# Residual block: three kinds of gated attention heads and a linear recurrence

A Trainium2 kernel in raw Bass, and a series of changes to it. Each change is traced through the code, then its result is given.

The sync engine streams weight units into the two buffers of `wraw`. The scalar engine writes each unit's rounded high part into a ring of three slots, or into `WAXH` for a unit without a slot, and the vector engine writes the remainder as the low part, so that the tensor engine multiplies with high and low parts into PSUM. After a first normalisation the program runs two groups of attention heads, merges them into a residual, runs a gated recurrence in four groups of three tiles, and then runs a third group of heads. Accumulations are evacuated by the scalar engine, the vector engine or both, and the gpsimd queue carries bias rows, residual spills and stores. Counting semaphores order the engines, among them `w_loaded`, `w_hi` and `w_lo` for the weights, `gemm_steps` for the tensor engine's progress, and `mx_ready`, `exp_done`, `pt_hi`, `pt_lo` and `o_done` for the heads.

## The inputs

The reference program's inputs, by name, type and shape:

~~~text
x: float32 [1, 512, 1024]
norm_gain: float32 [1, 1024]
w_in: float32 [1, 1024, 5544]
b_merge: float32 [1, 2, 1024]
rel_bias: float32 [1, 8, 513]
w_branch_a: float32 [1, 512, 1024]
w_branch_b: float32 [1, 512, 1024]
w_out: float32 [1, 1024, 1024]
final_norm_gain: float32 [1024]
norm_g_2: float32 [2, 1024]
final_g_2: float32 [1024]
lru_w_in_2: float32 [1, 1024, 3072]
lru_conv_w_2: float32 [1, 4, 1536]
lru_conv_b_2: float32 [1, 1536]
lru_wa_2: float32 [1, 12, 128, 128]
lru_ba_2: float32 [1, 1536]
lru_wx_2: float32 [1, 12, 128, 128]
lru_bx_2: float32 [1, 1536]
lru_a_param_2: float32 [1, 1536]
lru_w_out_2: float32 [1, 1536, 1024]
fox_w_in_2: float32 [1, 1024, 4112]
fox_b_f_2: float32 [1, 16]
fox_w_out_2: float32 [1, 1024, 1024]
~~~

## The kernel

This version passes the check below. Parts that the changes do not touch are left out, as marked.

~~~python
from contextlib import ExitStack
import numpy as np
S, D, P = 512, 1024, 128
KD = D // P
TB = S // P
HD = 64
CH = 64
TOPK = min(256, S // 4)
LRU_T = 12
LRU_G = 3
A_PAIRS, B_PAIRS, F_PAIRS = 4, 4, 8
PAIR_B0 = A_PAIRS
PAIR_F0 = A_PAIRS + B_PAIRS
PAIRS = A_PAIRS + B_PAIRS + F_PAIRS
EPS = 1e-6
BIG = 1e30
NOT_ADMITTED, TAKEN = -1e38, -3e38
EXT = 5 * P
RAW, RING = 2, 3
VEC = {}
_at = 0
for _name, _n in (("gain1", KD), ("final1", KD), ("gain2", KD), ("gain3", KD), ("final2", KD),
# ... lines 23 to 26 left out
NVEC = _at
CON = {"ident": 0, "rot_b": 128, "rot_i": 256, "tri": 384, "half": 512, "upto": 640}
NCON = 640 + S
# ... lines 30 to 48 left out
    def acc(name, blocks):
        accs.append((name, blocks))
    def whole(name):
        u = unit(name)
        acc(name, [(u, k) for k in range(KD)])
# ... lines 54 to 89 left out
        def ri(j):
            acc(("r", LRU_G * g + j), [(w, 2 * j)])
            acc(("i", LRU_G * g + j), [(w, 2 * j + 1)])
# ... lines 93 to 142 left out
PLAN = make_plan()
def build_program(nc, xT, vecs, rel_ext, b_f, consts, rope, wstream, outT):
# ... lines 145 to 147 left out
    ALU = mybir.AluOpType
    ACT = mybir.ActivationFunctionType
    AX = mybir.AxisListType.X
    units, widths, blocks_of = PLAN["units"], PLAN["widths"], PLAN["blocks"]
    acc_done, unit_free, number = PLAN["acc_done"], PLAN["unit_free"], PLAN["number"]
    NU = len(units)
# ... lines 154 to 164 left out
    BIAS_W = P * TB
    rows_dram = nc.dram_tensor("ext_bias_rows", (8, P, EXT), f32, kind="Internal").ap()
    res_dram = nc.dram_tensor("res_spill", (P, KD, S), f32, kind="Internal").ap()
    OFF = [0, P, 3 * P, 6 * P]
    NP = 10 * P
    S_PARTS = [(3,), (0, 2), (1,)]
    S_BANK = [0, 1, 0]
    S_COL = {3: 0, 0: 0, 2: P, 1: 0}
    M_COL = {3: 0, 0: 1, 2: 2, 1: 3}
    T_PARTS = [(0,), (1, 3), (2,)]
    T_BANK = [0, 1, 0]
    T_OFF = {0: 0, 1: 4 * P, 3: 7 * P, 2: 8 * P}
    WK = [0, 0, 2 * P, 5 * P, 9 * P]
    ctx = ExitStack()
    with ctx:
        def sb(name, shape, dt):
            return ctx.enter_context(nc.sbuf_tensor(name, shape, dt))
        def sem(name):
            return ctx.enter_context(nc.semaphore(name))
        XH = sb("xn_hi", [P, KD, S], f32r)
        XL = sb("xn_lo", [P, KD, S], f32r)
# ... lines 186 to 189 left out
        PTH = sb("probT_hi", [P, NP], f32r)
        PTL = sb("probT_lo", [P, NP], f32r)
# ... lines 192 to 215 left out
        def zone(first_kib, spec):
            with ExitStack() as z:
                if first_kib:
                    z.enter_context(nc.sbuf_tensor(f"below_{spec[0][0]}", [P, first_kib * 256], f32))
                return [z.enter_context(nc.sbuf_tensor(*x)) for x in spec]
# ... lines 221 to 227 left out
        VH, VL = zone(43, [("va_hi", [P, TB, S], f32r), ("va_lo", [P, TB, S], f32r)])
        YAH, YAL = zone(59, [("ya_hi", [P, 4, S], f32r), ("ya_lo", [P, 4, S], f32r)])
        GA, = zone(75, [("gate_a", [P, KD, S], f32)])
        XT, = zone(59, [("x_in", [P, KD, S], f32)])
        YBH, YBL = zone(43, [("yb_hi", [P, 4, S], f32r), ("yb_lo", [P, 4, S], f32r)])
        MGH, MGL = zone(0, [("merged_hi", [P, KD, S], f32r), ("merged_lo", [P, KD, S], f32r)])
        RES, = zone(75, [("res", [P, KD, S], f32)])
        YLH, YLL = zone(0, [("yl_hi", [P, LRU_T, S], f32r), ("yl_lo", [P, LRU_T, S], f32r)])
        LA, LX, LV, WAXH, WAXL = zone(48, [
# ... lines 237 to 239 left out
        VFH, VFL, YFH, YFL, CQ, CK = zone(16, [
# ... lines 241 to 244 left out
        GB = tmp[:, 2:4, :]
        pj = [ctx.enter_context(nc.psum_tensor(f"acc{i}", [P, S], f32)) for i in range(2)]
        sbank = [ctx.enter_context(nc.psum_tensor(f"scores{i}", [P, S], f32)) for i in range(2)]
        tbank = [ctx.enter_context(nc.psum_tensor(f"probT{i}", [P, S], f32)) for i in range(2)]
        obank = [ctx.enter_context(nc.psum_tensor(f"out{i}", [P, S], f32)) for i in range(2)]
# ... lines 250 to 316 left out
        def bank_of(name):
            return pj[number[name] % 2]
        def freed(name):
            return acc_free[number[name] % 2], number[name] // 2 + 1
        def cparts(negative, j):
            at = (3 * negative + j) * S // 2
            return prob[0:16, :, :].rearrange("h a b -> h (a b)")[:, at:at + S // 2].bitcast(bf16)
        @block.sync
        def _(sp):
            for i in range(4):
                sp.dma_start(XT[:, 2 * i:2 * i + 2, :], xT[:, 2 * i:2 * i + 2, :]).then_inc(x_loaded[i], 16)
            for u in range(NU):
                if u >= RAW:
                    sp.wait_ge(w_lo, u - RAW + 1)
                sp.dma_start(wraw[:, u % RAW, 0:widths[u]], wstream[u, :, 0:widths[u]])\
                  .then_inc(w_loaded[u % RAW], 16)
                if u == RAW - 1:
                    for dst, src in ((wk[:, 0:NCON], consts), (ROPE[:, :, :], rope),
                                     (bfb[:, :], b_f.to_broadcast([P, 16]))):
                        sp.dma_start(dst, src).then_inc(const_loaded, 16)
        @block.gpsimd
        def _(pool):
            pool.dma_start(rows_dram, bass.AP(rel_ext.tensor, 0, [[EXT, 8], [0, P], [1, EXT]])).then_inc(ext_written, 16)
            pool.wait_ge(ext_written, 16)
            for h in range(2 * A_PAIRS):
                if h >= 2:
                    pool.wait_ge(mx_ready, 3 * (h - 1))
                pool.dma_start(bias[:, h % 2, :], bass.AP(rows_dram.tensor, P * EXT * h + P - 1, [[EXT - 1, P], [1, S]]))\
                    .then_inc(bias_loaded[h % 2], 16)
                pool.wait_ge(bias_loaded[h % 2], 16 * (h // 2 + 1))
                pool.memset(bias[0:CH, h % 2, S - CH:S], -BIG).then_inc(bias_ready, 1)
            for t in range(KD):
                pool.wait_ge(mg_sum, t + 1)
                pool.dma_start(RES[:, t, :], xT[:, t, :]).then_inc(res_loaded[t], 16)
            for t in range(KD):
                pool.wait_ge(*freed(("lo", t)))
                pool.dma_start(res_dram[:, t, :], RES[:, t, :]).then_inc(res_spilled, 16)
            pool.wait_ge(xn_lo, 3 * KD)
            pool.wait_ge(res_spilled, 16 * KD)
            pool.memset(CQ[:, :, :], 1.0).then_inc(cum_ones, 1)
            pool.memset(CK[:, :, :], 1.0).then_inc(cum_ones, 1)
            pool.wait_ge(cum_ones, 2)
            pool.wait_ge(cum_split, 1)
            for g in range(4):
                for j in range(3):
                    pool.dma_start(CQ[32 * g + 3 + j:32 * g + 4 + j, :, :], cparts(0, j)[4 * g:4 * g + 4, :])\
                        .then_inc(cum_moved, 16)
                    pool.dma_start(CK[32 * g + j:32 * g + 1 + j, :, :], cparts(1, j)[4 * g:4 * g + 4, :])\
                        .then_inc(cum_moved, 16)
            pool.wait_ge(o_done, 2 * PAIRS)
            pool.dma_start(RES2[:, :, :], res_dram).then_inc(res_back, 16)
            pool.wait_ge(res_back, 16)
            for t in range(KD):
                pool.wait_ge(out_ready, t + 1)
                pool.dma_start(outT[:, t, :], RES2[:, t, :]).then_inc(out_stored, 16)
            pool.wait_ge(out_stored, 16 * KD)
        @block.tensor
        def _(pe):
# ... lines 375 to 383 left out
            def weights(u, b):
                if slot[u] is None:
                    return WAXH[:, b * P:b * P + P], WAXL[:, b * P:b * P + P]
                return whi[:, slot[u], b * P:b * P + P], wlo[:, slot[u], b * P:b * P + P]
            def close(name, i, last):
                u = blocks_of[name][i][0]
                if PLAN["last_use"][u] == (PLAN["order"][name], i) or i == len(blocks_of[name]) - 1:
                    last.then_inc(gemm_steps, 1)
            def gemm(name, rhs_hi, rhs_lo, first=0, end=None, ready=None):
                blocks = blocks_of[name]
# ... lines 394 to 424 left out
            def small_values(name, n, xbase=None):
# ... lines 426 to 430 left out
                for t in range(TB):
                    ts = slice(t * P, t * P + P)
                    o = bank_of(name)[:, t * n:t * n + n]
                    for k in range(KD):
# ... lines 435 to 437 left out
                        last = mm(o, XL[:, k, ts], wh, start=False, stop=k == KD - 1)
                last.then_inc(gemm_steps, 1)
            def rotate(name, rot, src):
                open_bank(name)
# ... lines 442 to 444 left out
            def sum_squares(name, src, count):
                open_bank(name)
                pe.wait_ge(sq_used, count)
                mm(bank_of(name)[:, :], ones[:, :], src, start=True, stop=True).then_inc(gemm_steps, 1)
            def scores(n, part):
                pair, r0 = n // 2, HD * (n % 2)
                rows = slice(r0, r0 + HD)
                if part == 0 and n % 2 == 0:
# ... lines 453 to 459 left out
                    if pair == PAIR_B0:
                        pe.wait_ge(consts_ready, 2)
                    if pair == PAIR_F0:
                        pe.wait_ge(cum_moved, 24 * 16)
# ... lines 464 to 467 left out
                for qb in S_PARTS[part]:
# ... lines 469 to 479 left out
                    elif pair >= PAIR_F0:
# ... lines 481 to 483 left out
                        last = mm(o[:, w - P:w], idbig[:, :], tri[:, :], start=False, stop=True)
                last.then_inc(s_done, 1)
            def transposes(n, part):
                if part == 0:
# ... lines 488 to 491 left out
                for kb in T_PARTS[part]:
                    for qb in range(kb, TB):
# ... lines 494 to 496 left out
                        col += P
                last.then_inc(t_done, 1)
            def outputs(n):
                pair = n // 2
                if n >= 2:
                    pe.wait_ge(o_taken, n - 1)
                for part in range(3):
                    pe.wait_ge(pt_lo, 3 * n + part + 1)
                    for kb in T_PARTS[part]:
# ... lines 506 to 514 left out
                        last = three(obank[n % 2][:, kb * P:S], vh, vl, PTH[:, ps], PTL[:, ps],
                                     kb == 0, kb == 2)
                last.then_inc(o_done, 1)
            def attention(n0, n1, fills, tail):
                for n in range(n0, n1 + 1):
                    names = fills[n] if n < n1 else tail
# ... lines 521 to 533 left out
                    if n > n0:
                        outputs(n - 1)
            pe.wait_ge(ones_ready, 1)
            sum_squares(("ssq", 0), sq[:, 0, :], KD - 1)
            values(("va", 0))
            small_values(("vbiw", 0), 72)
            pe.wait_ge(consts_ready, 1)
            for name in (("ik", 0), ("iq", 0), ("iq", 1), ("kb", 0)):
                gemm(name, XH, XL)
# ... lines 543 to 598 left out
            for kb in range(TB):
                last = mm(bank_of(("cum", 0))[0:16, kb * P:S], sp[:, 5, kb * 16:kb * 16 + 16],
                          upto[:, 0:S - kb * P], start=kb == 0, stop=kb == TB - 1)
            last.then_inc(gemm_steps, 1)
            values(("vf", 1))
            gemm(("q", PAIR_F0), XH, XL)
# ... lines 605 to 621 left out
        def vcol(tensor, name, i):
            return tensor[:, VEC[name] + i:VEC[name] + i + 1]
        def values_of(name):
            if name[0] == "va":
                return VH, VL, slice(0, S)
            return VFH, VFL, slice(name[1] * S, name[1] * S + S)
        def gated(n):
            pair = n // 2
            rows = slice(HD * (n % 2), HD * (n % 2) + HD)
            if pair < PAIR_B0:
                return rows, YAH[:, pair, :], YAL[:, pair, :]
            if pair < PAIR_F0:
                return rows, YBH[:, pair - PAIR_B0, :], YBL[:, pair - PAIR_B0, :]
            return rows, YFH[:, pair - PAIR_F0, :], YFL[:, pair - PAIR_F0, :]
        class Refill:
            def __init__(self, split):
                self.next, self.split = 0, split
            def need(self, name):
                for u, _ in blocks_of[name]:
                    self.upto(u)
            def upto(self, u):
                while self.next <= u:
                    self.split(self.next)
                    self.next += 1
            def after(self, name):
                while self.next < NU and unit_free.get(before.get(self.next), 0) <= acc_done[name]:
                    self.split(self.next)
                    self.next += 1
        @block.scalar
        def _(act):
            act.dma_start(vec[:, :], vecs).then_inc(vec_loaded, 16)
            A = act.activation
            def split(u):
                act.wait_ge(w_loaded[u % RAW], 16 * (u // RAW + 1))
                if u in before:
                    act.wait_ge(gemm_steps, unit_free[before[u]])
                dst = WAXH[:, :] if slot[u] is None else whi[:, slot[u], 0:widths[u]]
                A(dst, wraw[:, u % RAW, 0:widths[u]], ACT.Copy).then_inc(w_hi, 1)
            refill = Refill(split)
            def evacuate(name):
                kind, i = name
                refill.need(name)
                act.wait_ge(gemm_steps, acc_done[name])
                if kind not in ("va", "vf"):
                    ps = bank_of(name)
                if kind in ("va", "vf"):
                    vh, _, cols = values_of(name)
                    for t in range(TB):
                        A(vh[:, t, cols], tok[t][:, :], ACT.Copy).then_inc(v_hi, 1)
                elif kind == "vbiw":
                    src = ps[:, 0:72 * TB].rearrange("p (t n) -> p t n", n=72)[:, :, 0:HD]
                    A(VBH[:, :, 0:HD], src, ACT.Copy)
                    A(VBH[:, :, HD:P], src, ACT.Copy).then_inc(acc_act, 1)
                elif name in rope_number:
                    A(KH[:, 0, :], ps[:, :], ACT.Copy).then_inc(acc_act, 1)
                elif kind in ("q", "k"):
                    A((QH if kind == "q" else KH)[:, i % 2, :], ps[:, :], ACT.Copy,
                      scale=HD ** -0.5 if kind == "q" else 1.0).then_inc(acc_act, 1)
                elif kind in ("g", "gl"):
                    if kind == "g" and i >= 2:
                        act.wait_ge(o_taken, 2 * i - 2)
                    if kind == "gl" and i >= 2:
                        act.wait_ge(yl_f32, i - 1)
                    A(sg[:, i % 2, :], ps[:, :], ACT.Tanh, scale=0.5).then_inc(acc_act, 1)
                elif kind == "za":
                    A(GA[:, i, :], ps[:, :], ACT.Tanh, scale=0.5, bias=vcol(hvec, "bma", i))\
                        .then_inc(freed(name)[0], 1)
                elif kind == "zb":
                    if i == 0:
                        act.wait_ge(rope_lo, 8)
                    if i >= 2:
                        act.wait_ge(mg_sum, i - 1)
                    A(GB[:, i % 2, :], ps[:, :], ACT.Tanh, scale=0.5, bias=vcol(hvec, "bmb", i))\
                        .then_inc(freed(name)[0], 1)
                elif kind == "xb":
                    if i >= 2:
                        act.wait_ge(xc_ready, i - 1)
                    A(prob[:, i % 2, 3:3 + S], ps[:, :], ACT.Copy).then_inc(freed(name)[0], 1)
                elif kind in ("r", "i"):
                    if kind == "r" and i >= 1:
                        act.wait_ge(mult_sq, i)
                    A(tmp[:, 0 if kind == "r" else 1, :], ps[:, :], ACT.Tanh, scale=0.5,
                      bias=vcol(hvec, "ba" if kind == "r" else "bx", i)).then_inc(freed(name)[0], 1)
                refill.after(name)
            def rotated(name):
# ... lines 707 to 710 left out
            def exps(n, part):
                act.wait_ge(mx_ready, 3 * n + part + 1)
                for qb in S_PARTS[part]:
# ... lines 714 to 717 left out
                    last = A(p, src, ACT.Exp, bias=nmx[:, n % 2, c:c + 1],
                             accum_out=rs[:, n % 2, c:c + 1])
                last.then_inc(exp_done, 1)
            def transposed(n, part):
                act.wait_ge(t_done, 3 * n + part + 1)
                w = sum(S - kb * P for kb in T_PARTS[part])
                c = T_OFF[T_PARTS[part][0]]
                A(PTH[:, c:c + w], tbank[T_BANK[part]][:, 0:w], ACT.Copy).then_inc(pt_hi, 1)
            def y_parts(n):
                if n % 2 == 1:
                    act.wait_ge(o_taken, n + 1)
                    A(gated(n)[1], yt[:, (n // 2) % 2, :], ACT.Copy).then_inc(y_hi, 1)
            def attention(n0, n1, fills, tail):
                for n in range(n0, n1 + 1):
                    names = fills[n] if n < n1 else tail
                    if names and names[0][0] != "q_rot":
                        refill.need(names[0])
                    for part in range(3):
                        if n > n0:
                            transposed(n - 1, part)
                        if n < n1:
                            exps(n, part)
                        if part == 0 and n >= n0 + 2:
                            y_parts(n - 2)
                    for name in names:
                        if name[0] == "q_rot":
                            rotated(("q", name[1]))
                            refill.after(name)
                        else:
                            evacuate(name)
                y_parts(n1 - 1)
            squares = [0]
            def square(src, t, scale=1.0, into=None):
                if t == 0:
                    A(sq[:, into or 0, :], src, ACT.Square, scale=scale).then_inc(sq_ready, 1)
                else:
                    k = squares[0]
                    A(yt[:, k % 2, :], src, ACT.Square, scale=scale).then_inc(sq_ready, 1)
                    squares[0] += 1
            def normalised(r):
                for t in range(KD):
                    act.wait_ge(xn_f32, KD * r + t + 1)
                    A(XH[:, t, :], tmp[:, 2 + t % 2, :], ACT.Copy).then_inc(xn_hi, 1)
            for t in range(KD):
                if t % 2 == 0:
                    act.wait_ge(x_loaded[t // 2], 16)
                if t >= 3:
                    act.wait_ge(sq_used, t - 2)
                square(XT[:, t, :], t)
            refill.upto(RAW - 1)
            act.wait_ge(var_ready, 1)
            A(rstd[:, 0, :], tmp[:, 3, :], ACT.Sqrt).then_inc(root_ready, 1)
            normalised(0)
            evacuate(("va", 0))
            evacuate(("vbiw", 0))
            for name in (("ik", 0), ("iq", 0), ("iq", 1), ("kb", 0)):
                evacuate(name)
                rotated(name)
            for m in range(24):
                act.wait_ge(index_done, m + 1)
                if m >= 2:
                    act.wait_ge(index_sum, m - 1)
                w = P * (m // 8 + 2)
                A(prob[:, m % 2, 0:w], tok[m % 4][:, 0:w], ACT.Relu).then_inc(index_relu, 1)
            act.wait_ge(consts_ready, 1)
            for t in range(KD):
                evacuate(("za", t))
            evacuate(("q", 0))
            evacuate(("k", 0))
            act.wait_ge(ls_arg, 1)
            A(sp[:, 1, 0:LRU_T], sp[:, 1, 0:LRU_T], ACT.Exp).then_inc(ls_exp, 1)
            attention(0, 2 * PAIR_F0, slots_of_heads(0, PAIR_F0), [("zb", 0), ("zb", 1)])
            def merged(t):
                act.wait_ge(mg_sum, t + 1)
                A(MGH[:, t, :], yt[:, t % 2, :], ACT.Copy, scale=0.5).then_inc(mg_hi, 1)
# ... lines 793 to 798 left out
            def residual_squares(kind, used, finals=False):
                for t in range(KD):
# ... lines 801 to 803 left out
                    if finals:
                        if t > 1:
                            act.wait_ge(sq_used, used + 2 * (t - 1))
                        if t == 0:
                            A(sq[:, 0, :], src, ACT.Square).then_inc(sq_ready, 1)
                            A(sq[:, 1, :], src, ACT.Square, scale=vcol(vec, "final1", t)).then_inc(sq_ready, 1)
                        else:
                            A(yt[:, 0, :], src, ACT.Square).then_inc(sq_ready, 1)
                            A(yt[:, 1, :], src, ACT.Square, scale=vcol(vec, "final1", t)).then_inc(sq_ready, 1)
                    else:
                        if t >= 3:
# ... lines 815 to 821 left out
            def conv_parts(c):
                act.wait_ge(xc_ready, c + 1)
                A(PTH[:, (c % 2) * S:(c % 2) * S + S], prob[:, c % 2, 640:640 + S], ACT.Copy).then_inc(xc_hi, 1)
            def decays(c):
                j = c % LRU_G
                evacuate(("r", c))
                evacuate(("i", c))
                if c >= LRU_G:
                    act.wait_ge(yl_f32, c - LRU_G + 1)
                act.wait_ge(la_ready, c + 1)
                A(LA[:, j, :], tmp[:, 2, :], ACT.Exp)
                A(tmp[:, 3, :], tmp[:, 2, :], ACT.Exp, scale=2.0)
                A(sq[:, 0, :], tmp[:, 2, :], ACT.Tanh, scale=-1.0).then_inc(decay_ready, 1)
            def yl_parts(c):
                act.wait_ge(yl_f32, c + 1)
                A(YLH[:, c, :], yt[:, c % 2, :], ACT.Copy).then_inc(y_hi, 1)
# ... lines 838 to 861 left out
            act.wait_ge(ls_arg, 2)
            A(sp[:, 1, :], sp[:, 1, :], ACT.Exp).then_inc(ls_exp, 1)
            refill.after(("f", 0))
            evacuate(("vf", 0))
            evacuate(("vf", 1))
            evacuate(("q", PAIR_F0))
            evacuate(("k", PAIR_F0))
# ... lines 869 to 873 left out
        def _(dve):
            T = dve.tensor_tensor
            TS = dve.tensor_scalar
            STT = dve.scalar_tensor_tensor
            own = [0]
            def step(ins):
                own[0] += 1
                ins.then_inc(dve_own, 1)
            def settle():
                dve.wait_ge(dve_own, own[0])
            def split(u):
                dve.wait_ge(w_hi, u + 1)
                raw = wraw[:, u % RAW, 0:widths[u]]
                hi, lo = ((WAXH[:, :], WAXL[:, :]) if slot[u] is None else
                          (whi[:, slot[u], 0:widths[u]], wlo[:, slot[u], 0:widths[u]]))
                T(lo, raw, hi, ALU.subtract).then_inc(w_lo, 1)
            refill = Refill(split)
            def low(dst, src, hi, scale=1.0):
                if scale == 1.0:
                    return T(dst, src, hi, ALU.subtract)
                return STT(dst, src, scale, hi, ALU.mult, ALU.subtract)
            def evacuate(name):
                kind, i = name
                refill.need(name)
                if name in act_read:
                    dve.wait_ge(acc_act, act_read[name])
                elif kind not in ("va", "vf"):
                    dve.wait_ge(gemm_steps, acc_done[name])
                if kind in ("va", "vf"):
                    vh, vl, cols = values_of(name)
                    first = 0 if kind == "va" else TB * (1 + i)
                    for t in range(TB):
                        dve.wait_ge(v_hi, first + t + 1)
                        low(vl[:, t, cols], tok[t][:, :], vh[:, t, cols]).then_inc(v_lo, 1)
                    refill.after(name)
                    return
                ps, free = bank_of(name), freed(name)[0]
                if kind == "vbiw":
                    both = ps[:, 0:72 * TB].rearrange("p (t n) -> p t n", n=72)
                    low(VBL[:, :, 0:HD], both[:, :, 0:HD], VBH[:, :, 0:HD])
                    low(VBL[:, :, HD:P], both[:, :, 0:HD], VBH[:, :, HD:P])
                    TS(iw[:, :, :], both[:, :, HD:72], 8 ** -0.5 * 32 ** -0.5, None, ALU.mult).then_inc(free, 1)
                elif name in rope_number:
                    cos = ROPE[:, 2 if kind in ("ik", "iq") else 0, :]
                    low(KL[:, 0, :], ps[:, :], KH[:, 0, :])
                    T(tmp[:, 0, :], ps[:, :], cos, ALU.mult).then_inc(free, 1)
                elif kind in ("q", "k"):
                    hi, lo = (QH, QL) if kind == "q" else (KH, KL)
                    low(lo[:, i % 2, :], ps[:, :], hi[:, i % 2, :],
                        HD ** -0.5 if kind == "q" else 1.0).then_inc(free, 1)
                elif kind in ("g", "gl"):
                    STT(sg[:, i % 2, :], sg[:, i % 2, :], 1.0, ps[:, :], ALU.add, ALU.mult).then_inc(free, 1)
                refill.after(name)
# ... lines 927 to 940 left out
            def row_max(n, part):
                dve.wait_ge(s_done, 3 * n + part + 1)
                if n < 2 * A_PAIRS and part == 0:
                    dve.wait_ge(bias_ready, n + 1)
                for qb in S_PARTS[part]:
                    w, c = P * (qb + 1), M_COL[qb]
                    src = sbank[S_BANK[part]][:, S_COL[qb]:S_COL[qb] + w]
                    m = mx[:, n % 2, c:c + 1]
                    if n < 2 * A_PAIRS:
                        step(dve.tensor_tensor_reduce(
                            out=prob[:, n % 2, OFF[qb]:OFF[qb] + w], in0=src,
                            in1=bias[:, n % 2, S - w:S], scale=1.0, scalar=-3e38,
                            op0=ALU.add, op1=ALU.max, accum_out=m))
                    else:
                        step(dve.tensor_reduce(m, src, AX, ALU.max))
                settle()
                c0, k = M_COL[S_PARTS[part][0]], len(S_PARTS[part])
                TS(nmx[:, n % 2, c0:c0 + k], mx[:, n % 2, c0:c0 + k], -1.0, None, ALU.mult)\
                    .then_inc(mx_ready, 1)
            def probabilities(n):
# ... lines 961 to 963 left out
                for qb in range(TB):
                    p = prob[:, n % 2, OFF[qb]:OFF[qb] + P * (qb + 1)]
                    c = M_COL[qb]
                    last = TS(p, p, rcp[:, n % 2, c:c + 1], None, ALU.mult)
                last.then_inc(prob_ready, 1)
            def transposed(n, part):
                dve.wait_ge(pt_hi, 3 * n + part + 1)
                w = sum(S - kb * P for kb in T_PARTS[part])
                c = T_OFF[T_PARTS[part][0]]
                low(PTL[:, c:c + w], tbank[T_BANK[part]][:, 0:w], PTH[:, c:c + w]).then_inc(pt_lo, 1)
            tiles_y = [0]
            def take_output(n):
                rows, hi, lo = gated(n)
                dve.wait_ge(o_done, n + 1)
                pair = n // 2
                dve.wait_ge(*freed(("g", pair)))
                STT(yt[rows, pair % 2, :], obank[n % 2][rows, :], 0.5, sg[rows, pair % 2, :],
                    ALU.mult, ALU.mult).then_inc(o_taken, 1)
            def y_parts(n):
                if n % 2 == 1:
                    _, hi, lo = gated(n)
                    tiles_y[0] += 1
                    dve.wait_ge(o_taken, n + 1)
                    dve.wait_ge(y_hi, tiles_y[0])
                    low(lo, yt[:, (n // 2) % 2, :], hi).then_inc(y_lo, 1)
            def attention(n0, n1, fills, tail, extra):
                for n in range(n0, n1 + 1):
                    names = fills[n] if n < n1 else tail
                    if names and names[0][0] != "q_rot":
                        refill.need(names[0])
                    for part in range(3):
                        if n < n1:
                            row_max(n, part)
                        if n > n0:
                            transposed(n - 1, part)
                        if part == 0 and n >= n0 + 2:
                            take_output(n - 2)
                        if part == 1 and n >= n0 + 2:
                            y_parts(n - 2)
                    if n < n1:
                        probabilities(n)
                    extra(n)
                    for name in names:
                        if name[0] == "q_rot":
                            rotated(("q", name[1]))
                        else:
                            evacuate(name)
                take_output(n1 - 1)
                y_parts(n1 - 1)
            def one_square(t, used, buf, total=0):
                dve.wait_ge(sq_used, used)
                T(sq[:, total, :], sq[:, total, :], yt[:, buf, :], ALU.add).then_inc(sq_used, 1)
            def normalise(r, src, gain, root):
                def full(t):
                    if t >= 2:
                        dve.wait_ge(xn_lo, KD * r + t - 1)
                    STT(tmp[:, 2 + t % 2, :], src[:, t, :], gain(t), root, ALU.mult, ALU.mult)\
                        .then_inc(xn_f32, 1)
                def part(t):
                    dve.wait_ge(xn_hi, KD * r + t + 1)
                    low(XL[:, t, :], tmp[:, 2 + t % 2, :], XH[:, t, :]).then_inc(xn_lo, 1)
                full(0)
                for t in range(1, KD):
                    full(t)
                    part(t - 1)
                part(KD - 1)
            def log_sigmoid(src, n, dst, count):
                u, s, s2, p = (sp[:, j, 0:n] for j in (1, 2, 3, 4))
                STT(u, src, -1.0, src, ALU.mult, ALU.min).then_inc(ls_arg, 1)
                dve.wait_ge(ls_exp, count)
                step(TS(s, u, 2.0, None, ALU.add))
                settle()
                step(dve.reciprocal(s, s))
                settle()
                step(T(s, s, u, ALU.mult))
                settle()
                step(T(s2, s, s, ALU.mult))
                settle()
                step(TS(p, s2, 1.0 / 17, None, ALU.mult))
                settle()
                for k in range(7, 0, -1):
                    step(STT(p, p, 1.0 / (2 * k + 1), s2, ALU.add, ALU.mult))
                    settle()
                step(STT(p, p, 1.0, s, ALU.add, ALU.mult))
                settle()
                step(TS(s, src, 0.0, None, ALU.min))
                settle()
                STT(dst, p, -2.0, s, ALU.mult, ALU.add).then_inc(ls_ready, 1)
            dve.memset(ones[:, :], 1.0).then_inc(ones_ready, 1)
            for t in range(1, KD):
                dve.wait_ge(sq_ready, t + 1)
                one_square(t, t - 1, (t - 1) % 2)
            def inverse_variance(name, dst):
                dve.wait_ge(gemm_steps, acc_done[name])
                TS(dst, bank_of(name)[:, :], 1.0 / D, EPS, ALU.mult, ALU.add).then_inc(freed(name)[0], 1)
                dve.wait_ge(*freed(name))
                return dve.reciprocal(dst, dst)
            inverse_variance(("ssq", 0), tmp[:, 3, :]).then_inc(var_ready, 1)
            refill.upto(RAW - 1)
            dve.wait_ge(vec_loaded, 16)
            dve.wait_ge(root_ready, 1)
            normalise(0, XT, lambda t: vcol(vec, "gain1", t), rstd[:, 0, :])
            dve.wait_ge(const_loaded, 48)
            con = lambda name, n=P: wk[:, CON[name]:CON[name] + n]
            step(dve.tensor_copy(ident[:, :], con("ident")))
            dve.tensor_copy(rotb[:, :], con("rot_b"))
            dve.tensor_copy(roti[:, :], con("rot_i"))
            dve.tensor_copy(tri[:, :], con("tri"))
            dve.tensor_copy(MB[:, 0:P], con("half"))
            dve.tensor_copy(upto[:, :], con("upto", S))
            settle()
            TS(idbig[:, :], ident[:, :], BIG, None, ALU.mult)
            step(T(g12[:, :], vec[:, VEC["final1"]:VEC["final1"] + KD],
                   vec[:, VEC["gain2"]:VEC["gain2"] + KD], ALU.mult))
            TS(hvec[:, :], vec[:, :], 0.5, None, ALU.mult).then_inc(consts_ready, 1)
            dve.wait_ge(consts_ready, 1)
            evacuate(("va", 0))
            evacuate(("vbiw", 0))
# ... lines 1082 to 1084 left out
            for m in range(24):
                j, h = m // 8 + 1, m % 8
                w = P * (j + 1)
                dve.wait_ge(index_relu, m + 1)
                src, dst = prob[:, m % 2, 0:w], wk[:, WK[j]:WK[j] + w]
                if h == 0:
                    TS(dst, src, iw[:, j, 0:1], None, ALU.mult).then_inc(index_sum, 1)
                else:
                    dve.wait_ge(index_sum, m)
                    STT(dst, src, iw[:, j, h:h + 1], dst, ALU.mult, ALU.add).then_inc(index_sum, 1)
            dve.wait_ge(index_sum, 24)
            for j in (1, 2, 3):
# ... lines 1097 to 1115 left out
            def select(n):
                for _ in range(2 if n < 2 else 1):
                    if left[0] > 0:
                        top_round()
                        left[0] -= 1
                        if left[0] == 0:
                            settle()
                            TS(MB[:, P:NP], wk[:, :], TAKEN, -1.0, ALU.is_equal, ALU.add)\
                                .then_inc(consts_ready, 1)
            log_sigmoid(vec[:, VEC["ap"]:VEC["ap"] + LRU_T], LRU_T, sp[:, 5, 0:LRU_T], 1)
            dve.wait_ge(ls_ready, 1)
# ... lines 1127 to 1187 left out
            def convolve(c):
                xb, xc = prob[:, c % 2, :], prob[:, c % 2, 640:640 + S]
                refill.need(("xb", c))
                dve.wait_ge(*freed(("xb", c)))
                if c >= 2:
                    dve.wait_ge(mult_sq, c - 1)
                tap = lambda i: vcol(vec, "conv_w", 4 * c + i)
                step(TS(xc, xb[:, 3:3 + S], tap(3), vcol(vec, "conv_b", c), ALU.mult, ALU.add))
                for i in (2, 1):
                    settle()
                    step(STT(xc, xb[:, i:i + S], tap(i), xc, ALU.mult, ALU.add))
                settle()
                STT(xc, xb[:, 0:S], tap(0), xc, ALU.mult, ALU.add).then_inc(xc_ready, 1)
                refill.after(("xb", c))
                dve.wait_ge(xc_ready, c + 1)
                dve.wait_ge(xc_hi, c + 1)
                cs = slice((c % 2) * S, (c % 2) * S + S)
                low(PTL[:, cs], xc, PTH[:, cs]).then_inc(xc_lo, 1)
            def decays(c):
                j = c % LRU_G
                refill.need(("i", c))
                settle()
                dve.wait_ge(*freed(("r", c)))
                TS(tmp[:, 2, :], tmp[:, 0, :], 1.0, nsp4[:, c:c + 1], ALU.add, ALU.mult).then_inc(la_ready, 1)
                dve.wait_ge(*freed(("i", c)))
                STT(LX[:, j, :], tmp[:, 1, :], 1.0, prob[:, c % 2, 640:640 + S], ALU.add, ALU.mult)
                refill.after(("i", c))
            def squared_mult(c):
                dve.wait_ge(decay_ready, c + 1)
                STT(LV[:, c % LRU_G, :], tmp[:, 3, :], 1.0, sq[:, 0, :], ALU.add, ALU.mult).then_inc(mult_sq, 1)
            def residual_x1(t):
                STT(RES[:, t, :], RES[:, t, :], vcol(vec, "final1", t), rstd[:, 0, :], ALU.mult, ALU.mult)
            def scan(c):
                j = c % LRU_G
                dve.wait_ge(mult_ready, c // LRU_G + 1)
                step(T(LX[:, j, :], LX[:, j, :], LV[:, j, :], ALU.mult))
                settle()
                step(dve.tensor_tensor_scan(LV[:, j, :], LA[:, j, :], LX[:, j, :], 0.0, ALU.mult, ALU.add))
                settle()
                dve.wait_ge(*freed(("gl", c)))
                STT(yt[:, c % 2, :], sg[:, c % 2, :], 0.5, LV[:, j, :], ALU.mult, ALU.mult).then_inc(yl_f32, 1)
            def yl_parts(c):
                tiles_y[0] += 1
                dve.wait_ge(yl_f32, c + 1)
                dve.wait_ge(y_hi, tiles_y[0])
                low(YLL[:, c, :], yt[:, c % 2, :], YLH[:, c, :]).then_inc(y_lo, 1)
            for g in range(LRU_T // LRU_G):
                c = LRU_G * g
                convolve(c)
                convolve(c + 1)
                decays(c)
                squared_mult(c)
                convolve(c + 2)
                decays(c + 1)
                residual_x1(2 * g)
                squared_mult(c + 1)
                evacuate(("gl", c))
                decays(c + 2)
                residual_x1(2 * g + 1)
                squared_mult(c + 2)
                scan(c)
                evacuate(("gl", c + 1))
                yl_parts(c)
                scan(c + 1)
                evacuate(("gl", c + 2))
                yl_parts(c + 1)
                scan(c + 2)
                yl_parts(c + 2)
            residual("lo", RES, 3 * KD, 3 * (KD - 1), KD - 1)
            inverse_variance(("ssq", 3), tmp[:, 0, :]).then_inc(var_ready, 1)
            dve.wait_ge(root_ready, 3)
            normalise(2, RES, lambda t: vcol(vec, "gain3", t), rstd[:, 0, :])
            refill.need(("f", 0))
            dve.wait_ge(gemm_steps, acc_done[("f", 0)])
            for t in range(TB):
                last = T(sp[:, 0, t * 16:t * 16 + 16], bank_of(("f", 0))[:, t * 16:t * 16 + 16], bfb[:, :], ALU.add)
            last.then_inc(freed(("f", 0))[0], 1)
            dve.wait_ge(*freed(("f", 0)))
            log_sigmoid(sp[:, 0, :], 64, sp[:, 5, :], 2)
            refill.after(("f", 0))
            dve.wait_ge(res_spilled, 16 * KD)
            evacuate(("vf", 0))
            dve.wait_ge(gemm_steps, acc_done[("cum", 0)])
            rest = tmp[0:16, 0, :]
            dve.tensor_copy(rest, bank_of(("cum", 0))[0:16, :]).then_inc(freed(("cum", 0))[0], 1)
            dve.wait_ge(*freed(("cum", 0)))
            for j in range(3):
                step(dve.tensor_copy(cparts(0, j), rest))
                settle()
                if j < 2:
                    step(T(rest, rest, cparts(0, j), ALU.subtract))
                last = TS(cparts(1, j), cparts(0, j), -1.0, None, ALU.mult)
                settle()
            last.then_inc(cum_split, 1)
            evacuate(("vf", 1))
            evacuate(("q", PAIR_F0))
            evacuate(("k", PAIR_F0))
            attention(2 * PAIR_F0, 2 * PAIRS, slots_of_heads(PAIR_F0, PAIRS), [], lambda n: None)
            dve.wait_ge(res_back, 16)
            residual("fo", RES2, 4 * KD, 4 * (KD - 1), 2 * (KD - 1))
            inverse_variance(("ssq", 4), tmp[:, 0, :]).then_inc(var_ready, 1)
            dve.wait_ge(root_ready, 4)
            for t in range(KD):
                STT(RES2[:, t, :], RES2[:, t, :], vcol(vec, "final2", t), rstd[:, 0, :], ALU.mult, ALU.mult)\
                    .then_inc(out_ready, 1)
def constants():
    con = np.zeros((P, NCON), np.float32)
    con[:, 0:P] = np.eye(P)
    tables = np.zeros((P, 4, S), np.float32)
    for i, (head, rot) in enumerate(((HD, HD // 4), (32, 32 // 4))):
        half = rot // 2
        inv = (np.float32(500000.0) ** (-np.arange(half, dtype=np.float32) / np.float32(half))).astype(np.float32)
        ang = (np.arange(S, dtype=np.float32)[:, None] * inv[None, :]).astype(np.float32).astype(np.float64)
        tables[:, 2 * i] = 1.0
        for base in range(0, P, head):
            for j in range(half):
                a, b = base + j, base + half + j
                con[b, CON[("rot_b", "rot_i")[i]] + a] = -1.0
                con[a, CON[("rot_b", "rot_i")[i]] + b] = 1.0
                tables[a, 2 * i] = tables[b, 2 * i] = np.cos(ang[:, j])
                tables[a, 2 * i + 1] = tables[b, 2 * i + 1] = np.sin(ang[:, j])
    p = np.arange(P)[:, None]
    con[:, CON["tri"]:CON["tri"] + P] = np.where(np.arange(P)[None, :] > p, -1.0, 0.0)
    con[:, CON["half"]:CON["half"] + P] = np.where((np.arange(P)[None, :] >= CH) & (p < CH), -1.0, 0.0)
    con[:, CON["upto"]:CON["upto"] + S] = np.arange(S)[None, :] >= p
# ... lines 1313 to 1315 left out
    def columns(w, c0, n, k0=0, k1=None):
        part = w[k0 * P:(w.shape[0] if k1 is None else k1 * P), c0:c0 + n]
        return part.reshape(-1, P, n).transpose(1, 0, 2).reshape(P, -1)
# ... lines 1319 to 1362 left out
def kernel(**inputs):
# ... lines 1364 to 1390 left out
    args = [nc.dram_tensor("in_" + k, v.shape, mybir.dt.from_np(v.dtype), kind="ExternalInput").ap()
            for k, v in arrays.items()]
    out = nc.dram_tensor("outT", (P, KD, S), mybir.dt.float32, kind="ExternalOutput").ap()
# ... lines 1394 to 1397 left out
~~~

## The check

Each version is built for the chip and then run in the instruction-level simulator with its race detector on. The run must end, and the outputs must be finite and agree with the reference within bounds. A version can fail by a data race (a PSUM bank conflict among them), a semaphore race, a deadlock, NaN or inf, wrong values, a read of memory that it has not written, or a refusal by the build. The simulator fills memory that was never written with NaN and refuses most reads of bytes that still belong to an earlier tile.

## Change 1, to the kernel above

This one passes the check and is taken as given; later changes start from it.

~~~diff
--- before.py
+++ after.py
@@ -330,10 +330,6 @@
                     sp.wait_ge(w_lo, u - RAW + 1)
                 sp.dma_start(wraw[:, u % RAW, 0:widths[u]], wstream[u, :, 0:widths[u]])\
                   .then_inc(w_loaded[u % RAW], 16)
-                if u == RAW - 1:
-                    for dst, src in ((wk[:, 0:NCON], consts), (ROPE[:, :, :], rope),
-                                     (bfb[:, :], b_f.to_broadcast([P, 16]))):
-                        sp.dma_start(dst, src).then_inc(const_loaded, 16)
         @block.gpsimd
         def _(pool):
             pool.dma_start(rows_dram, bass.AP(rel_ext.tensor, 0, [[EXT, 8], [0, P], [1, EXT]])).then_inc(ext_written, 16)
@@ -650,6 +646,8 @@
         @block.scalar
         def _(act):
             act.dma_start(vec[:, :], vecs).then_inc(vec_loaded, 16)
+            for dst, src in ((wk[:, 0:NCON], consts), (ROPE[:, :, :], rope), (bfb[:, :], b_f.to_broadcast([P, 16]))):
+                act.dma_start(dst, src).then_inc(const_loaded, 16)
             A = act.activation
             def split(u):
                 act.wait_ge(w_loaded[u % RAW], 16 * (u // RAW + 1))
@@ -764,7 +762,7 @@
                 if t >= 3:
                     act.wait_ge(sq_used, t - 2)
                 square(XT[:, t, :], t)
-            refill.upto(RAW - 1)
+            refill.after(("ssq", 0))
             act.wait_ge(var_ready, 1)
             A(rstd[:, 0, :], tmp[:, 3, :], ACT.Sqrt).then_inc(root_ready, 1)
             normalised(0)
@@ -887,7 +885,13 @@
                 hi, lo = ((WAXH[:, :], WAXL[:, :]) if slot[u] is None else
                           (whi[:, slot[u], 0:widths[u]], wlo[:, slot[u], 0:widths[u]]))
                 T(lo, raw, hi, ALU.subtract).then_inc(w_lo, 1)
-            refill = Refill(split)
+            class Late(Refill):
+                last = None
+                def after(self, name):
+                    if self.last is not None:
+                        super().after(self.last)
+                    self.last = name
+            refill = Late(split)
             def low(dst, src, hi, scale=1.0):
                 if scale == 1.0:
                     return T(dst, src, hi, ALU.subtract)
@@ -992,10 +996,10 @@
                     if names and names[0][0] != "q_rot":
                         refill.need(names[0])
                     for part in range(3):
+                        if n > n0:
+                            transposed(n - 1, part)
                         if n < n1:
                             row_max(n, part)
-                        if n > n0:
-                            transposed(n - 1, part)
                         if part == 0 and n >= n0 + 2:
                             take_output(n - 2)
                         if part == 1 and n >= n0 + 2:
~~~

## Change 2, on top of change 1

~~~diff
--- before.py
+++ after.py
@@ -634,11 +634,9 @@
                 self.next, self.split = 0, split
             def need(self, name):
                 for u, _ in blocks_of[name]:
-                    self.upto(u)
-            def upto(self, u):
-                while self.next <= u:
-                    self.split(self.next)
-                    self.next += 1
+                    while self.next <= u:
+                        self.split(self.next)
+                        self.next += 1
             def after(self, name):
                 while self.next < NU and unit_free.get(before.get(self.next), 0) <= acc_done[name]:
                     self.split(self.next)
@@ -1057,13 +1055,13 @@
             for t in range(1, KD):
                 dve.wait_ge(sq_ready, t + 1)
                 one_square(t, t - 1, (t - 1) % 2)
+            refill.after(("ssq", 0))
             def inverse_variance(name, dst):
                 dve.wait_ge(gemm_steps, acc_done[name])
                 TS(dst, bank_of(name)[:, :], 1.0 / D, EPS, ALU.mult, ALU.add).then_inc(freed(name)[0], 1)
                 dve.wait_ge(*freed(name))
                 return dve.reciprocal(dst, dst)
             inverse_variance(("ssq", 0), tmp[:, 3, :]).then_inc(var_ready, 1)
-            refill.upto(RAW - 1)
             dve.wait_ge(vec_loaded, 16)
             dve.wait_ge(root_ready, 1)
             normalise(0, XT, lambda t: vcol(vec, "gain1", t), rstd[:, 0, :])
~~~

`Refill.upto` is folded into `need`, and the vector engine's `refill.upto(RAW - 1)` after `var_ready` is replaced by `refill.after(("ssq", 0))` before `inverse_variance`. Two things are to be checked: whether `w_lo` reaches the counts needed to load every unit the scalar engine splits before `root_ready`, and whether `need` in `evacuate(("va", 0))` splits all units that `values(("va", 0))` reads.

On the vector engine `refill` is a `Late`, whose `last` starts as `None`. The new `refill.after(("ssq", 0))` is its first call, so it stores the name and splits nothing. With `refill.upto(RAW - 1)` removed, the first vector split lies in `evacuate(("va", 0))`, behind `dve.wait_ge(root_ready, 1)`; up to there `w_lo` is 0. The scalar engine's `refill` is a plain `Refill`. Its `after(("ssq", 0))` takes units 0, 1 and 2, the three that find an empty slot with `RING` at 3. Unit 2 needs `w_loaded[0]` at 32, and the sync engine loads unit 2 only after `w_lo` reaches 1.

The circle is closed. The vector engine waits for `root_ready`; the `Sqrt` that gives it stands behind the split of unit 2 in the scalar queue, which the Trainium skill's page "PSUM — Partial Sum Buffer" describes as strict FIFO; that split waits for the load; the load waits for `w_lo`; and `w_lo` waits for the vector engine.

`need` still walks every unit of `blocks_of[name]`, so the folding of `upto` loses nothing, but the vector engine never gets to that call.

Verdict: it deadlocks.

Result: the version deadlocked.

~~~text
DeadlockException: Deadlock detected!
simulate(): machine quiescent with 28 timeline(s) still parked — deadlock:
  core 0 I-10266: parked on DeviceAcquire { device: Engine { engine: Activation, component: WAIT_STAGE }, role: OTHER, parts: DeviceParts { mask: 65535, mode: 0 } }
  core 0 I-349: parked on SemWait { wait: SyncWait { sync_type: semaphore, id: 149, ant_name: Some("row_max_ready"), wait_mode: sem_ge_imm, wait_value: Some(3), wait_reg: None }, receive_overhead_ns: 8 }
  core 0 I-460: parked on SemWait { wait: SyncWait { sync_type: semaphore, id: 142, ant_name: Some("w_lo_ready"), wait_mode: sem_ge_imm, wait_value: Some(1), wait_reg: None }, receive_overhead_ns: 12 }
[cut]
~~~

## Change 3, on top of change 1

~~~diff
--- before.py
+++ after.py
@@ -762,7 +762,7 @@
                 if t >= 3:
                     act.wait_ge(sq_used, t - 2)
                 square(XT[:, t, :], t)
-            refill.after(("ssq", 0))
+            refill.upto(RAW - 1)
             act.wait_ge(var_ready, 1)
             A(rstd[:, 0, :], tmp[:, 3, :], ACT.Sqrt).then_inc(root_ready, 1)
             normalised(0)
~~~

The scalar engine's first refill, before its wait on `var_ready`, goes from `refill.after(("ssq", 0))` back to `refill.upto(RAW - 1)`. Two things are to be checked: whether the vector engine needs no `w_hi` count above `RAW` before `root_ready` and `normalise` complete, and whether `need` in the scalar `evacuate(("va", 0))` splits every remaining unit of that accumulation before the `gemm_steps` wait.

Before `root_ready` the vector engine splits weights only in `refill.upto(RAW - 1)`, units 0 and 1, which wait for `w_hi` at 1 and 2. The scalar engine's `refill.upto(RAW - 1)` splits the same two units ahead of its wait on `var_ready`; both loads are issued without a wait since u < `RAW`. So `w_hi` reaches 2 and `w_lo` reaches 2. `normalise` then waits on `xn_hi` and on the vector engine's own `xn_lo`. The eight `xn_hi` come from `normalised(0)`, which follows the `Sqrt` and waits only on `xn_f32`. No third `w_hi` is asked for.

The scalar `evacuate(("va", 0))` opens with `refill.need(name)`, which splits from unit 2 up to the last unit in `blocks_of[name]`; the wait on `gemm_steps` is the next line. Unit 2 needs `w_lo` at 1 and unit 3 needs it at 2, both present. A later unit u needs `w_lo` at u - 1, given by the vector engine's own `need`, which trails the scalar engine and waits only for `w_hi`. From unit 3 on the scalar split also waits for `gemm_steps` to release the slot's earlier owner, whose two parts are given by then or come from that same `need`. The tensor engine therefore gets every unit of the accumulation whose end is awaited.

Verdict: it passes the check.

Result: the version passed the check.

## Change 4, on top of change 1

~~~diff
--- before.py
+++ after.py
@@ -762,7 +762,7 @@
                 if t >= 3:
                     act.wait_ge(sq_used, t - 2)
                 square(XT[:, t, :], t)
-            refill.after(("ssq", 0))
+            refill.upto(RAW - 1)
             act.wait_ge(var_ready, 1)
             A(rstd[:, 0, :], tmp[:, 3, :], ACT.Sqrt).then_inc(root_ready, 1)
             normalised(0)
@@ -1063,7 +1063,6 @@
                 dve.wait_ge(*freed(name))
                 return dve.reciprocal(dst, dst)
             inverse_variance(("ssq", 0), tmp[:, 3, :]).then_inc(var_ready, 1)
-            refill.upto(RAW - 1)
             dve.wait_ge(vec_loaded, 16)
             dve.wait_ge(root_ready, 1)
             normalise(0, XT, lambda t: vcol(vec, "gain1", t), rstd[:, 0, :])
~~~

The scalar engine's first refill returns to `refill.upto(RAW - 1)`, and the vector engine's `refill.upto(RAW - 1)` after `var_ready` is deleted. Two things are to be checked: whether the vector engine reaches `need` in `evacuate(("va", 0))` without any event that depends on `w_lo`, and whether the scalar engine requires no `w_loaded` count beyond the first `RAW` units until then.

With its `upto` gone, the vector engine makes no split before `evacuate(("va", 0))`. On the way it waits for `sq_ready`, for `gemm_steps` from `sum_squares`, which multiplies `ones` by `sq` and reads no weights, for `vec_loaded`, `root_ready`, `xn_hi` and `const_loaded` at 48, and for its own `sq_used`, `acc_free`, `dve_own`, `xn_lo` and `consts_ready`. The vectors and the three constant loads are issued first on the scalar queue without a wait. None of these events stands behind `w_lo`.

The scalar engine splits units 0 and 1, each needing `w_loaded` at 16 for its buffer. The sync engine issues both loads freely because u < `RAW`. The scalar engine then awaits `var_ready`, gives `root_ready`, and gives eight `xn_hi` in `normalised(0)`. No call before its `evacuate(("va", 0))` asks for unit 2, that is for `w_loaded[0]` at 32 and `w_lo` at 1. All eight `xn_hi` precede that wait, so the vector engine arrives at its own `need`, finds `w_hi` at 2, and splits unit 0. `w_lo` becomes 1, the sync engine loads unit 2, and both engines go on in turn; from unit 3 on the scalar split also waits for the tensor engine to release the slot's earlier owner, whose parts come from these same splits.

Verdict: it passes the check.

Result: the version passed the check.
